# Last layer's FFN: token-major down projection accumulated in PSUM, with the final norm, residual and output rewritten to match

A Trainium2 kernel in Tile, reviewed for correctness before it was run.

## The reference

~~~python
import jax
import jax.numpy as jnp
from jax import lax
import numpy as np
D_MODEL = 1024
BATCH = 1
SEQ = 256
DEPTH = 2
GRID_W = 64
CTX_LEN = 256
HEAD_DIM = 64
N_BRANCH = 4
BRANCH_W = 256
MLA_HEADS = 4
MLA_NOPE = 64
MLA_ROPE = 32
MLA_V = 64
MLA_Q_RANK = 256
MLA_KV_RANK = 256
ML_HEADS = 4
ML_HEAD_DIM = 64
ML_CHUNK = 128
WG_HEADS = 4
WG_KV_HEADS = 2
WINDOW = 128
Q_BLOCK = 128
FN_GROUPS = 4
FN_GROUP_W = 64
D_FF = 2816
ROPE_BASE = 10000.0
EPS = 1e-6
IN_SPLITS = (MLA_Q_RANK, MLA_KV_RANK, MLA_ROPE,
             ML_HEADS * ML_HEAD_DIM, ML_HEADS * ML_HEAD_DIM, ML_HEADS * ML_HEAD_DIM, ML_HEADS * ML_HEAD_DIM, 4 * ML_HEADS,
             WG_HEADS * HEAD_DIM, WG_KV_HEADS * HEAD_DIM, WG_KV_HEADS * HEAD_DIM,
             FN_GROUPS * FN_GROUP_W)
D_IN = sum(IN_SPLITS)
kernel_name = "hybrid_dit_mla_mlstm_swa_fnet"
def rmsnorm(x, g):
    x32 = x.astype(jnp.float32)
    y = x32 * lax.rsqrt(jnp.mean(x32 * x32, axis=-1, keepdims=True) + EPS)
    return (y * g.astype(jnp.float32)).astype(x.dtype)
def split_cols(u, sizes):
    idx = [int(i) for i in np.cumsum(sizes)[:-1]]
    return jnp.split(u, idx, axis=-1)
def to_heads(u, n_heads):
    b, n, _ = u.shape
    return u.reshape(b, n, n_heads, -1).transpose(0, 2, 1, 3)
def from_heads(y):
    b, h, n, d = y.shape
    return y.transpose(0, 2, 1, 3).reshape(b, n, h * d)
def axial_rope(x, row, col):
    d = x.shape[-1]
    half = d // 2
    nf = half // 2
    inv = ROPE_BASE ** (-jnp.arange(nf, dtype=jnp.float32) / nf)
    ang_r = row.astype(jnp.float32)[:, None] * inv
    ang_c = col.astype(jnp.float32)[:, None] * inv
    def rot(xh, ang):
        x1, x2 = xh[..., :nf], xh[..., nf:]
        cos, sin = jnp.cos(ang), jnp.sin(ang)
        return jnp.concatenate([x1 * cos - x2 * sin, x1 * sin + x2 * cos], axis=-1)
    x32 = x.astype(jnp.float32)
    out = jnp.concatenate([rot(x32[..., :half], ang_r), rot(x32[..., half:], ang_c)], axis=-1)
    return out.astype(x.dtype)
def dwconv3(x, w):
    xp = jnp.pad(x, ((0, 0), (1, 1), (0, 0)))
    return xp[:, :-2] * w[0] + xp[:, 1:-1] * w[1] + xp[:, 2:] * w[2]
def softmax_attend(q, k, v, scale):
    s = jnp.einsum('bhqd,bhkd->bhqk', q, k).astype(jnp.float32) * scale
    p = jax.nn.softmax(s, axis=-1).astype(v.dtype)
    return jnp.einsum('bhqk,bhkd->bhqd', p, v)
def blocked_dense_attend(q, k, v, scale):
    b, h, n, d = q.shape
    nb = n // Q_BLOCK
    qb = q.reshape(b, h, nb, Q_BLOCK, d).transpose(2, 0, 1, 3, 4)
    out = lax.map(lambda qi: softmax_attend(qi, k, v, scale), qb)
    return out.transpose(1, 2, 0, 3, 4).reshape(b, h, n, -1)
def window_attend(q, k, v, kc, vc, sink):
    b, hq, n, d = q.shape
    hkv = k.shape[1]
    g = hq // hkv
    nb = n // Q_BLOCK
    scale = d ** -0.5
    qb = q.reshape(b, hkv, g, nb, Q_BLOCK, d)
    def band(t):
        tp = jnp.pad(t, ((0, 0), (0, 0), (WINDOW, WINDOW), (0, 0))).reshape(b, hkv, nb + 2, Q_BLOCK, d)
        return jnp.concatenate([tp[:, :, :-2], tp[:, :, 1:-1], tp[:, :, 2:]], axis=3)
    kb, vb = band(k), band(v)
    blk = jnp.arange(nb)[:, None, None]
    qpos = blk * Q_BLOCK + jnp.arange(Q_BLOCK)[None, :, None]
    kpos = blk * Q_BLOCK - WINDOW + jnp.arange(3 * Q_BLOCK)[None, None, :]
    valid = (jnp.abs(kpos - qpos) <= WINDOW) & (kpos >= 0) & (kpos < n)
    s_loc = jnp.einsum('bhgnqd,bhnkd->bhgnqk', qb, kb).astype(jnp.float32) * scale
    s_loc = jnp.where(valid, s_loc, -jnp.inf)
    s_ctx = jnp.einsum('bhgnqd,bhcd->bhgnqc', qb, kc).astype(jnp.float32) * scale
    c_len = kc.shape[2]
    s_sink = jnp.broadcast_to(sink.astype(jnp.float32).reshape(1, hkv, g, 1, 1, 1), (b, hkv, g, nb, Q_BLOCK, 1))
    p = jax.nn.softmax(jnp.concatenate([s_sink, s_ctx, s_loc], axis=-1), axis=-1).astype(v.dtype)
    out = (jnp.einsum('bhgnqc,bhcd->bhgnqd', p[..., 1:1 + c_len], vc)
           + jnp.einsum('bhgnqk,bhnkd->bhgnqd', p[..., 1 + c_len:], vb))
    return out.reshape(b, hq, n, d)
def ctx_sink_attend(q, kc, vc, sink):
    b, hq, c_len, d = q.shape
    hkv = kc.shape[1]
    g = hq // hkv
    qg = q.reshape(b, hkv, g, c_len, d)
    s = jnp.einsum('bhgqd,bhkd->bhgqk', qg, kc).astype(jnp.float32) * d ** -0.5
    s_sink = jnp.broadcast_to(sink.astype(jnp.float32).reshape(1, hkv, g, 1, 1), (b, hkv, g, c_len, 1))
    p = jax.nn.softmax(jnp.concatenate([s_sink, s], axis=-1), axis=-1)[..., 1:].astype(vc.dtype)
    return jnp.einsum('bhgqk,bhkd->bhgqd', p, vc).reshape(b, hq, c_len, d)
def mla_q(cq, g_qa, w_uq, pos):
    q = to_heads(rmsnorm(cq, g_qa) @ w_uq, MLA_HEADS)
    if pos is not None:
        q = jnp.concatenate([q[..., :MLA_NOPE], axial_rope(q[..., MLA_NOPE:], *pos)], axis=-1)
    return q
def mla_kv(ckv, kr, g_kva, w_ukv, pos):
    kv = to_heads(rmsnorm(ckv, g_kva) @ w_ukv, MLA_HEADS)
    k_nope, v = kv[..., :MLA_NOPE], kv[..., MLA_NOPE:]
    kr = kr[:, None]
    if pos is not None:
        kr = axial_rope(kr, *pos)
    k = jnp.concatenate([k_nope, jnp.broadcast_to(kr, k_nope.shape[:3] + (MLA_ROPE,))], axis=-1)
    return k, v
def mlstm_scan(q, k, v, log_i, log_f, state):
    bsz, nh, n, d = q.shape
    nc = n // ML_CHUNK
    def chunks(t):
        t = t.astype(jnp.float32)
        return jnp.moveaxis(t.reshape(t.shape[:2] + (nc, ML_CHUNK) + t.shape[3:]), 2, 0)
    tril = jnp.tril(jnp.ones((ML_CHUNK, ML_CHUNK), dtype=bool))
    def step(carry, xs):
        c_st, n_st, m_st = carry
        qc, kc, vc, li, lf = xs
        cum = jnp.cumsum(lf, axis=-1)
        log_d = jnp.where(tril, cum[..., :, None] - cum[..., None, :] + li[..., None, :], -jnp.inf)
        log_inter = cum + m_st[..., None]
        m_t = jnp.maximum(log_inter, jnp.max(log_d, axis=-1))
        w_intra = jnp.exp(log_d - m_t[..., None])
        w_inter = jnp.exp(log_inter - m_t)
        s = jnp.einsum('bhtd,bhsd->bhts', qc, kc) * w_intra
        num = jnp.einsum('bhts,bhse->bhte', s, vc) + w_inter[..., None] * jnp.einsum('bhtd,bhde->bhte', qc, c_st)
        den = jnp.sum(s, axis=-1) + w_inter * jnp.einsum('bhtd,bhd->bht', qc, n_st)
        h = num / jnp.maximum(jnp.abs(den), jnp.exp(-m_t))[..., None]
        c_last = cum[..., -1]
        log_w = c_last[..., None] - cum + li
        m_new = jnp.maximum(c_last + m_st, jnp.max(log_w, axis=-1))
        w = jnp.exp(log_w - m_new[..., None])
        decay = jnp.exp(c_last + m_st - m_new)
        c_new = decay[..., None, None] * c_st + jnp.einsum('bhs,bhsd,bhse->bhde', w, kc, vc)
        n_new = decay[..., None] * n_st + jnp.einsum('bhs,bhsd->bhd', w, kc)
        return (c_new, n_new, m_new), h
    xs = (chunks(q), chunks(k), chunks(v), chunks(log_i), chunks(log_f))
    state, h = lax.scan(step, state, xs)
    return jnp.moveaxis(h, 0, 2).reshape(bsz, nh, n, d).astype(q.dtype), state
def mlstm_prep(uq, uk, uv, ug, w_conv, b_gates):
    qk = jax.nn.silu(dwconv3(jnp.concatenate([uq, uk], axis=-1), w_conv))
    q, k = jnp.split(qk, 2, axis=-1)
    q = to_heads(q, ML_HEADS)
    k = to_heads(k, ML_HEADS) * ML_HEAD_DIM ** -0.5
    v = to_heads(uv, ML_HEADS)
    bsz, n, _ = ug.shape
    gt = (ug.astype(jnp.float32) + b_gates.astype(jnp.float32)).reshape(bsz, n, 4, ML_HEADS).transpose(2, 0, 3, 1)
    return q, k, v, gt[0], jax.nn.log_sigmoid(gt[1]), gt[2], jax.nn.log_sigmoid(gt[3])
def mlstm_branch(lat, ctx, w_conv, b_gates, ctx_out):
    uq, uk, uv, uo, ug = lat
    cq, ck, cv, co, cg = ctx
    q, k, v, i_f, f_f, i_b, f_b = mlstm_prep(uq, uk, uv, ug, w_conv, b_gates)
    qc, kc, vc, ic_f, fc_f, ic_b, fc_b = mlstm_prep(cq, ck, cv, cg, w_conv, b_gates)
    bsz = q.shape[0]
    zero = (jnp.zeros((bsz, ML_HEADS, ML_HEAD_DIM, ML_HEAD_DIM), jnp.float32),
            jnp.zeros((bsz, ML_HEADS, ML_HEAD_DIM), jnp.float32),
            jnp.zeros((bsz, ML_HEADS), jnp.float32))
    flip = lambda t: jnp.flip(t, axis=2)
    hc_f, st_f = mlstm_scan(qc, kc, vc, ic_f, fc_f, zero)
    h_f, _ = mlstm_scan(q, k, v, i_f, f_f, st_f)
    hc_b, st_b = mlstm_scan(flip(qc), flip(kc), flip(vc), flip(ic_b), flip(fc_b), zero)
    h_b, _ = mlstm_scan(flip(q), flip(k), flip(v), flip(i_b), flip(f_b), st_b)
    y = jax.nn.sigmoid(uo) * from_heads(h_f + flip(h_b))
    if not ctx_out:
        return y, None
    yc = jax.nn.sigmoid(co) * from_heads(hc_f + flip(hc_b))
    return y, yc
def fourier_mix(u):
    bsz, n, _ = u.shape
    z = jnp.fft.fftn(u.astype(jnp.float32).reshape(bsz, n, FN_GROUPS, FN_GROUP_W), axes=(1, 3), norm="ortho")
    return jnp.real(z).reshape(bsz, n, FN_GROUPS * FN_GROUP_W).astype(u.dtype)
def merge(h, ys, w_gate, b_gate, w_branch, w_out):
    acc = jax.nn.sigmoid(h @ w_gate[0] + b_gate[0]) * (ys[0] @ w_branch[0])
    for s in range(1, N_BRANCH):
        acc = acc + jax.nn.sigmoid(h @ w_gate[s] + b_gate[s]) * (ys[s] @ w_branch[s])
    return acc @ w_out
def token_mixer(h, hc, lp, row, col, ctx_out):
    u = split_cols(h @ lp["w_in"], IN_SPLITS)
    uc = split_cols(hc @ lp["w_in"], IN_SPLITS)
    pos = (row, col)
    scale_a = (MLA_NOPE + MLA_ROPE) ** -0.5
    qa = mla_q(u[0], lp["g_qa"], lp["w_uq"], pos)
    ka, va = mla_kv(u[1], u[2], lp["g_kva"], lp["w_ukv"], pos)
    kca, vca = mla_kv(uc[1], uc[2], lp["g_kva"], lp["w_ukv"], None)
    ya = from_heads(blocked_dense_attend(qa, jnp.concatenate([kca, ka], axis=2),
                                         jnp.concatenate([vca, va], axis=2), scale_a))
    yb, ybc = mlstm_branch(tuple(u[3:8]), tuple(uc[3:8]), lp["w_ml_conv"], lp["b_ml_gates"], ctx_out)
    qw = axial_rope(to_heads(u[8], WG_HEADS), row, col)
    kw = axial_rope(to_heads(u[9], WG_KV_HEADS), row, col)
    vw = to_heads(u[10], WG_KV_HEADS)
    kcw, vcw = to_heads(uc[9], WG_KV_HEADS), to_heads(uc[10], WG_KV_HEADS)
    yc = from_heads(window_attend(qw, kw, vw, kcw, vcw, lp["wg_sink"]))
    yd = fourier_mix(u[11])
    y = merge(h, [ya, yb, yc, yd], lp["w_gate"], lp["b_gate"], lp["w_branch"], lp["w_out"])
    if not ctx_out:
        return y, None
    yca = from_heads(softmax_attend(mla_q(uc[0], lp["g_qa"], lp["w_uq"], None), kca, vca, scale_a))
    ycc = from_heads(ctx_sink_attend(to_heads(uc[8], WG_HEADS), kcw, vcw, lp["wg_sink"]))
    ycd = fourier_mix(uc[11])
    y_ctx = merge(hc, [yca, ybc, ycc, ycd], lp["w_gate"], lp["b_gate"], lp["w_branch"], lp["w_out"])
    return y, y_ctx
def conv_ffn(h, w_up, w_conv, b_conv, w_down):
    a, v = jnp.split(h @ w_up, 2, axis=-1)
    a = dwconv3(a, w_conv) + b_conv
    return (jax.nn.silu(a) * v) @ w_down
def setup_inputs(seed: int = 0) -> dict:
    key = jax.random.key(seed)
    ks = jax.random.split(key, 32)
    f32 = jnp.float32
    L, D = DEPTH, D_MODEL
    def nrm(k, shape, scale=1.0):
        return jax.random.normal(k, shape, f32) * scale
    def gain(k, shape):
        return 1.0 + nrm(k, shape, 0.05)
    f_bias = jnp.linspace(3.0, 6.0, ML_HEADS, dtype=f32)
    b_ml_gates = jnp.concatenate([
        nrm(ks[14], (L, ML_HEADS), 0.1),
        f_bias + nrm(ks[15], (L, ML_HEADS), 0.1),
        nrm(ks[16], (L, ML_HEADS), 0.1),
        f_bias + nrm(ks[17], (L, ML_HEADS), 0.1)], axis=-1)
    return {
        "x": nrm(ks[0], (BATCH, SEQ, D)),
        "c": nrm(ks[1], (BATCH, D)),
        "ctx": nrm(ks[2], (BATCH, CTX_LEN, D)),
        "c_ctx": nrm(ks[3], (D,)),
        "w_mod": nrm(ks[4], (L, D, 6 * D), 0.5 * D ** -0.5),
        "b_mod": nrm(ks[5], (L, 6 * D), 0.02),
        "g_pre_mix": gain(ks[6], (L, D)),
        "g_post_mix": gain(ks[7], (L, D)),
        "g_pre_ffn": gain(ks[8], (L, D)),
        "g_post_ffn": gain(ks[9], (L, D)),
        "w_in": nrm(ks[10], (L, D, D_IN), D ** -0.5),
        "g_qa": gain(ks[11], (L, MLA_Q_RANK)),
        "w_uq": nrm(ks[12], (L, MLA_Q_RANK, MLA_HEADS * (MLA_NOPE + MLA_ROPE)), MLA_Q_RANK ** -0.5),
        "g_kva": gain(ks[13], (L, MLA_KV_RANK)),
        "w_ukv": nrm(ks[18], (L, MLA_KV_RANK, MLA_HEADS * (MLA_NOPE + MLA_V)), MLA_KV_RANK ** -0.5),
        "w_ml_conv": nrm(ks[19], (L, 3, 2 * ML_HEADS * ML_HEAD_DIM), 3 ** -0.5),
        "b_ml_gates": b_ml_gates,
        "wg_sink": nrm(ks[20], (L, WG_HEADS), 0.5),
        "w_gate": nrm(ks[21], (L, N_BRANCH, D, D), D ** -0.5),
        "b_gate": nrm(ks[22], (L, N_BRANCH, D), 0.02),
        "w_branch": nrm(ks[23], (L, N_BRANCH, BRANCH_W, D), BRANCH_W ** -0.5),
        "w_out": nrm(ks[24], (L, D, D), D ** -0.5),
        "w_up": nrm(ks[25], (L, D, 2 * D_FF), D ** -0.5),
        "w_ffn_conv": nrm(ks[26], (L, 3, D_FF), 3 ** -0.5),
        "b_ffn_conv": nrm(ks[27], (L, D_FF), 0.02),
        "w_down": nrm(ks[28], (L, D_FF, D), D_FF ** -0.5),
    }
def reference(x, c, ctx, c_ctx, w_mod, b_mod, g_pre_mix, g_post_mix, g_pre_ffn, g_post_ffn,
              w_in, g_qa, w_uq, g_kva, w_ukv, w_ml_conv, b_ml_gates, wg_sink,
              w_gate, b_gate, w_branch, w_out, w_up, w_ffn_conv, b_ffn_conv, w_down):
    n = x.shape[1]
    rows = n // GRID_W
    row = jnp.repeat(jnp.arange(rows, dtype=jnp.int32), GRID_W)
    col = jnp.tile(jnp.arange(GRID_W, dtype=jnp.int32), rows)
    xc = ctx
    for l in range(DEPTH):
        ctx_out = l < DEPTH - 1
        mod = jax.nn.silu(c) @ w_mod[l] + b_mod[l]
        mod_c = jax.nn.silu(c_ctx) @ w_mod[l] + b_mod[l]
        sh1, sc1, g1, sh2, sc2, g2 = jnp.split(mod[:, None, :], 6, axis=-1)
        shc1, scc1, gc1, shc2, scc2, gc2 = jnp.split(mod_c, 6, axis=-1)
        lp = {"w_in": w_in[l], "g_qa": g_qa[l], "w_uq": w_uq[l], "g_kva": g_kva[l], "w_ukv": w_ukv[l],
              "w_ml_conv": w_ml_conv[l], "b_ml_gates": b_ml_gates[l], "wg_sink": wg_sink[l],
              "w_gate": w_gate[l], "b_gate": b_gate[l], "w_branch": w_branch[l], "w_out": w_out[l]}
        h = rmsnorm(x, g_pre_mix[l]) * (1 + sc1) + sh1
        hc = rmsnorm(xc, g_pre_mix[l]) * (1 + scc1) + shc1
        y, y_ctx = token_mixer(h, hc, lp, row, col, ctx_out)
        x = x + g1 * rmsnorm(y, g_post_mix[l])
        h2 = rmsnorm(x, g_pre_ffn[l]) * (1 + sc2) + sh2
        x = x + g2 * rmsnorm(conv_ffn(h2, w_up[l], w_ffn_conv[l], b_ffn_conv[l], w_down[l]), g_post_ffn[l])
        if ctx_out:
            xc = xc + gc1 * rmsnorm(y_ctx, g_post_mix[l])
            hc2 = rmsnorm(xc, g_pre_ffn[l]) * (1 + scc2) + shc2
            xc = xc + gc2 * rmsnorm(conv_ffn(hc2, w_up[l], w_ffn_conv[l], b_ffn_conv[l], w_down[l]), g_post_ffn[l])
    return x
_drawn_inputs = setup_inputs
def setup_inputs(seed=0):
    import zlib
    import numpy as np
    out = dict(_drawn_inputs(seed))
    spreads = {}
    factors = {'g_post_ffn': 2.732,
     'g_qa': 8.0,
     'g_kva': 8.0,
     'wg_sink': 8.0,
     'b_gate': 8.0,
     'b_ffn_conv': 7.67}
    for name, (base, spread) in spreads.items():
        noise = np.random.default_rng([zlib.crc32(name.encode()), seed]).standard_normal(out[name].shape)
        drawn = base * np.exp(spread * noise) if base else spread * noise
        out[name] = jnp.asarray(drawn.astype(out[name].dtype))
    for name, factor in factors.items():
        out[name] = (out[name] * factor).astype(out[name].dtype)
    return out
~~~

## The kernel before

This version passed the check below.

Parts that the change does not touch are left out, as marked.

~~~python
from contextlib import ExitStack, nullcontext
from itertools import chain
import numpy as np
import concourse.bass as bass
import concourse.tile as tile
from concourse import mybir
from concourse._compat import with_exitstack
F32 = mybir.dt.float32
F32R = mybir.dt.float32r
BF16 = mybir.dt.bfloat16
I32 = mybir.dt.int32
AF = mybir.ActivationFunctionType
ALU = mybir.AluOpType
AX = mybir.AxisListType
D = 1024
KT = D // 128
SEQ = 256
CTX = 256
T = CTX + SEQ
NT = T // 128
L = 2
D_FF = 2816
NF = D_FF // 128
GRID_W = 64
EPS = 1e-6
BIG = 1e30
MLA_SCALE = 96.0 ** -0.5
WG_SCALE = 0.125
V_BMOD, V_GPRE, V_GPOST, V_GPREF, V_GPOSTF = 0, 48, 56, 64, 72
V_GQA, V_GKVA, V_MLCONV, V_BGATE = 80, 82, 84, 96
V_FCONV, V_FB, V_MLB, V_SINK, V_N = 128, 194, 216, 232, 236
C_ID, C_ONE, C_DFT, C_CC, C_CS = 0, 128, 256, 768, 896
C_WCOS, C_WSIN, C_MCOS, C_MSIN = 1024, 1280, 1536, 1792
C_TU, C_TL, C_K = 2048, 2176, 2304
C_MASK, C_N = 2304, 2816
WMAX = 1024
FG = (8, 7, 7)
NA, NB = 432, 256
KA, KB = 2, 4
AHEAD = 2
LOOK = 2
HOLD = (1, 3)
def constants():
    c = np.zeros((128, C_N), np.float64)
    i = np.arange(128)
    c[:, C_ID:C_ID + 128] = np.eye(128)
    c[:, C_ONE:C_ONE + 128] = 1.0
    n = np.arange(256)
    ang = 2 * np.pi * ((n[:, None] * n[None, :]) % 256) / 256
    dft = np.concatenate([np.cos(ang)[:, 0:129], np.sin(ang)[:, 1:128]], 1) / 16
    c[:, C_DFT:C_DFT + 512] = dft.reshape(2, 128, 256).transpose(1, 0, 2).reshape(128, 512)
    m = np.arange(64)
    ang = 2 * np.pi * ((m[:, None] * m[None, :]) % 64) / 64
    for g in range(2):
        s = slice(64 * g, 64 * g + 64)
        c[s, C_CC + 64 * g:C_CC + 64 * g + 64] = np.cos(ang) / 8
        c[s, C_CS + 64 * g:C_CS + 64 * g + 64] = -np.sin(ang) / 8
    row, col = (n // GRID_W).astype(np.float32), (n % GRID_W).astype(np.float32)
    def tables(nf):
        inv = (np.float32(10000.0) ** (-np.arange(nf, dtype=np.float32) / np.float32(nf))).astype(np.float32)
        cos, sin = [], []
        for pos in (row, col):
            a = (inv[:, None] * pos[None, :]).astype(np.float32)
            cos += [np.cos(a.astype(np.float64))] * 2
            sin += [-np.sin(a.astype(np.float64)), np.sin(a.astype(np.float64))]
        return np.concatenate(cos), np.concatenate(sin)
    wc, ws = tables(16)
    mc, msn = tables(8)
    for g in range(2):
        c[64 * g:64 * g + 64, C_WCOS:C_WCOS + 256] = wc
        c[64 * g:64 * g + 64, C_WSIN:C_WSIN + 256] = ws
    for g in range(2):
        c[64 * g:64 * g + 32, C_MCOS:C_MCOS + 256] = mc
# ... lines 74 to 80 left out
def fm(a):
    return np.swapaxes(a.reshape(a.shape[:-1] + (-1, 128)), -1, -2)
def tiles_fm(w):
    l, k, m = w.shape
    return w.reshape(l, k // 128, 128, m // 128, 128).transpose(0, 3, 2, 1, 4).reshape(l, m // 128, 128, -1)
def pack(x, c, ctx, c_ctx, w_mod, b_mod, g_pre_mix, g_post_mix, g_pre_ffn, g_post_ffn,
         w_in, g_qa, w_uq, g_kva, w_ukv, w_ml_conv, b_ml_gates, wg_sink,
         w_gate, b_gate, w_branch, w_out, w_up, w_ffn_conv, b_ffn_conv, w_down):
    A = {}
    A["x"] = np.concatenate([ctx[0], x[0]], 0).T.reshape(KT, 128, T).transpose(1, 0, 2)
    A["c"] = np.stack([fm(c[0]), fm(c_ctx)], -1).reshape(128, 16)
    A["consts"] = constants()
    w = w_mod.reshape(L, KT, 128, 48, 4, 32)
    w = np.concatenate([w[:, :, :, a:b] for a, b in [(i + j, i + j + 2) for i in (0, 2, 4, 6) for j in (0, 8)] + [(16, 48)]], 3).reshape(L, KT, 128, 6, 8, 4, 32)
    A["wmod"] = w.transpose(0, 3, 1, 2, 5, 4, 6).reshape(L, 6, KT, 128, 1024)
    w = w[0].reshape(KT // 2, 2, 128, 6, 2, 4, 4, 32)[:, :, :, 0:2]
    A["wmod0"] = w.transpose(3, 4, 0, 2, 1, 6, 5, 7).reshape(2, 2, KT // 2, 128, 1024)
    gates = np.concatenate([b_ml_gates[:, 0:4], b_ml_gates[:, 8:12], b_ml_gates[:, 4:8], b_ml_gates[:, 12:16]], 1)
    A["vecs"] = np.concatenate([
        fm(b_mod), fm(g_pre_mix), fm(g_post_mix), fm(g_pre_ffn), fm(g_post_ffn), fm(g_qa), fm(g_kva),
        fm(w_ml_conv).transpose(0, 2, 1, 3).reshape(L, 128, 12),
        fm(b_gate).transpose(0, 2, 1, 3).reshape(L, 128, 32),
        fm(w_ffn_conv).transpose(0, 2, 1, 3).reshape(L, 128, 3 * NF), fm(b_ffn_conv),
        np.broadcast_to(gates[:, None], (L, 128, 16)), np.broadcast_to(wg_sink[:, None], (L, 128, 4))], 2)
    assert A["vecs"].shape[2] == V_N
    o = np.cumsum([0, 256, 256, 32, 256, 256, 256, 256, 16, 256, 128, 128, 256])
    seg = [w_in[:, :, o[i]:o[i + 1]] for i in range(12)]
    wq = seg[8]
    fmc = np.concatenate([seg[0], seg[1], seg[3], seg[4], seg[6],
                          wq[:, :, 0:64], wq[:, :, 128:192], wq[:, :, 64:128], wq[:, :, 192:256], seg[9]], 2)
    A["win"] = tiles_fm(fmc)
    g = seg[7]
    g = np.concatenate([g[:, :, 0:4], g[:, :, 8:12], g[:, :, 4:8], g[:, :, 12:16]], 2)
    for n, t in (("wta", np.concatenate([seg[5], seg[10], g, seg[2]], 2)), ("wtb", seg[11])):
        A[n] = t.reshape(L, KT, 128, -1).transpose(0, 2, 1, 3).reshape(L, 128, -1)
    q = w_uq.reshape(L, 2, 128, 4, 96)
    zz = np.zeros((L, 2, 128, 32), w_uq.dtype)
    heads = []
    for h in range(4):
        nope, rope = q[:, :, :, h, :64], q[:, :, :, h, 64:]
        heads.append(np.concatenate([nope, rope, zz] if h % 2 == 0 else [rope, zz, nope], 3))
    A["wuq"] = np.stack(heads, 1).transpose(0, 3, 1, 2, 4).reshape(L, 128, 1024)
    kv = w_ukv.reshape(L, 2, 128, 4, 128)
    A["wukv"] = np.concatenate([kv[..., :64].reshape(L, 2, 128, 256), kv[..., 64:].reshape(L, 2, 128, 256)], 3) \
        .transpose(0, 2, 1, 3).reshape(L, 128, 1024)
    A["wgate"] = tiles_fm(w_gate.transpose(0, 2, 1, 3).reshape(L, D, 4 * D))
    A["wbr"] = w_branch.reshape(L, 4, 2, 128, 2, 512).transpose(0, 1, 4, 3, 2, 5).reshape(L, 4, 2, 128, 1024)
    A["wout"] = tiles_fm(w_out)
    up = tiles_fm(w_up).reshape(L, 2, NF, 128, 1024)
    A["wup"] = up.transpose(0, 2, 1, 3, 4)
    A["wdn"] = tiles_fm(w_down)
    return {k: np.ascontiguousarray(v) for k, v in A.items()}
class Net:
    def __init__(self, ctx, tc, A, dbg=None):
        self.tc, self.nc, self.A, self.dbg = tc, tc.nc, A, dbg
        pool = lambda n, **k: ctx.enter_context(tc.tile_pool(name=n, **k))
        self.cp = pool("cp", bufs=1)
        self.wp = pool("wp", bufs=3)
        self.up = pool("up", bufs=16)
        self.hp = pool("hp", bufs=16)
        self.tp = pool("tp", bufs=6)
        self.sp = pool("sp", bufs=3)
        self.dp = pool("dp", bufs=2, space=bass.MemoryType.DRAM)
        self.ps = pool("ps", bufs=4, space=bass.MemoryType.PSUM)
        self.n = 0
    def nm(self, s):
        self.n += 1
        return f"{s}_{self.n}"
    def u(self, shape, dt=F32):
        return self.up.tile([128] + list(shape), dt, tag="u", name=self.nm("u"))
    def t2(self, shape, dt=F32, tag="t2", bufs=None):
        tag = {"kwg": "kr", "P": "pp", "PT": "pp", "ytm": "pp", "dg": "pp", "yt": "pp", "cv": "pp"}.get(tag, tag)
        bufs = {"t2": 8, "rs": 2, "kr": 2, "pp": 5, "tg": 2}[tag]
        return self.tp.tile([128] + list(shape), dt, tag=tag, name=self.nm(tag), bufs=bufs)
    def sm(self, shape, tag, dt=F32, bufs=3):
        return self.sp.tile([128] + list(shape), dt, tag=tag, name=self.nm(tag), bufs=bufs)
    def pg(self, shape):
        return self.ps.tile([128] + list(shape), F32, tag="g", name=self.nm("pg"), bufs=3)
    def pa(self, shape):
        return self.ps.tile([128] + list(shape), F32, tag="a", name=self.nm("pa"), bufs=5)
    def pf(self, shape):
        self.turn = not getattr(self, "turn", False)
        return self.pa(shape) if self.turn else self.pg(shape)
    def weights(self, src, cols, ahead=False):
        return self.parts(self.staged(src, cols), cols, ahead)
    def staged(self, src, cols):
        st = self.wp.tile([128, WMAX], F32, tag="st", name=self.nm("st"))
        self.nc.sync.dma_start(out=st[:, :cols], in_=src)
        return st
    def parts(self, st, cols, ahead=False):
# ... lines 171 to 173 left out
        else:
            hi = self.wp.tile([128, WMAX], F32R, tag="wh", name=self.nm("wh"))
            lo = self.wp.tile([128, WMAX], F32R, tag="wl", name=self.nm("wl"))
        nc.scalar.copy(hi[:, :cols], st[:, :cols])
        nc.vector.tensor_tensor(lo[:, :cols], st[:, :cols], hi.bitcast(F32)[:, :cols], op=ALU.subtract)
        return hi, lo
    def stream(self, srcs):
        first = [self.staged(*s) for s in srcs[:LOOK + 1]]
        yield
        got = [self.parts(t, n) for t, (_, n) in zip(first, srcs)]
        yield
        for i in range(len(srcs)):
            while len(got) < min(i + 1 + LOOK, len(srcs)):
                got.append(self.weights(*srcs[len(got)]))
            yield got[i]
    def mm3_steps(self, out, pairs, n=None):
        mm = self.nc.tensor.matmul
        n = n or len(pairs)
        for i, (ah, al, bh, bl) in enumerate(pairs):
            mm(out, ah, bh, start=i == 0, stop=False)
            mm(out, ah, bl, start=False, stop=False)
            mm(out, al, bh, start=False, stop=i == n - 1)
            yield 3 * bh.shape[-1]
    def mm3(self, out, pairs):
        for _ in self.mm3_steps(out, pairs):
            pass
    def gemm_steps(self, out, w, x, cols, k0=0, m=128, ms=128, off=0):
        wh, wl = w
        pairs = []
        for k, (xh, xl) in enumerate(x):
            s = slice(off + (k0 + k) * ms, off + (k0 + k) * ms + m)
            pairs.append((wh[:, s], wl[:, s], xh[:, cols], xl[:, cols]))
        return self.mm3_steps(out, pairs)
    def gemm(self, *args, **kw):
        for _ in self.gemm_steps(*args, **kw):
            pass
    def fill(self, us):
        self.owed = min(self.owed, 0) + us * 2400
        while self.owed > 0 and self.fillers:
            try:
                self.owed -= next(self.fillers[0])
            except StopIteration:
                self.fillers.pop(0)
    def finish(self, f):
        while f in self.fillers:
            self.fill(1)
        self.owed = 0
    def gemm_tm(self, outs, x, ws, n, kg):
        steps = []
        for tt, out in outs:
            cols = slice(tt * 128, tt * 128 + 128)
            pairs = []
            for k, (xh, xl) in enumerate(x):
                s = slice((k % kg) * n, (k % kg) * n + n)
                pairs.append((k // kg, s, xh[:, cols], xl[:, cols]))
            steps.append(self.mm3_steps(out, ((xh, xl, ws[i][0][:, s], ws[i][1][:, s]) for i, s, xh, xl in pairs), len(pairs)))
        return zip(*steps, strict=True)
    def split(self, hi, lo, src, scale=None):
        nc = self.nc
        if scale is None:
            nc.scalar.copy(hi, src)
            nc.vector.tensor_tensor(lo, src, hi.bitcast(F32), op=ALU.subtract)
        else:
            nc.scalar.activation(hi, src, AF.Copy, scale=scale)
            nc.vector.scalar_tensor_tensor(lo, src, scale, hi.bitcast(F32), op0=ALU.mult, op1=ALU.subtract)
    def stack_q(self, dst, src, cols):
        nc = self.nc
        for i in range(2):
            own, oth = slice(64 * i, 64 * i + 64), slice(64 - 64 * i, 128 - 64 * i)
            nc.scalar.copy(dst[own, i, cols], src[own, cols])
            nc.vector.tensor_tensor(dst[oth, i, cols], src[own, cols], dst.bitcast(F32)[own, i, cols], op=ALU.subtract)
    def stack_k(self, hi, lo, src, cols):
        nc = self.nc
        for i in range(2):
# ... lines 248 to 250 left out
            nc.vector.tensor_tensor(lo[own, cols], src[own, cols], hi.bitcast(F32)[own, i, cols], op=ALU.subtract)
    def rsqrt(self, v, room=()):
        nc = self.nc
        room = iter(room)
# ... lines 255 to 315 left out
    def new_pair(self):
        return tuple(self.hp.tile([128, T], F32R, tag="h", name=self.nm(n)) for n in ("hh", "hl"))
    def new_h(self):
        return [self.new_pair() for _ in range(KT)]
    def modulate(self, h, m, segs, r, Am, Bm, vector=False):
        for _ in self.modulate_steps(h, m, segs, r, Am, Bm, vector):
            pass
    def modulate_steps(self, h, m, segs, r, Am, Bm, vector=False):
        nc = self.nc
        oc = self.span(segs)
# ... lines 326 to 367 left out
    def unfold(self, r, o):
        J = r.shape[-1]
        self.nc.vector.transpose(o.rearrange("p (j r) -> p j r", r=32), r.unsqueeze(2).to_broadcast([128, J, 32]))
    def post_end(self, segs, more, room=()):
# ... lines 372 to 375 left out
        J = w // 32
# ... lines 377 to 394 left out
        with self.in_order():
# ... lines 396 to 405 left out
            self.unfold(self.rsqrt(v2, [lambda: self.unfold(r, self.rb[:, oc]), *room]), self.rx[:, oc])
    def closing(self, ws, product, segs, G, more):
        self.rb, self.rx = (self.t2([T], tag="rs") for _ in range(2))
        for i, seg in enumerate(segs):
# ... lines 410 to 434 left out
    def residual(self, m, segs):
        self.scale(m, segs)
        self.add(m, segs)
    def in_order(self):
        return self.tc.manual_schedule(engines={mybir.EngineType.DVE})
    def span(self, segs):
        return slice(segs[0][0].start, segs[-1][0].stop)
    def xcols(self, m, oc):
        return self.x[m][:, oc.start - self.xc0:oc.stop - self.xc0]
    def streams(self, c0):
        return [(slice(s, s + 256), 1 if s == 0 else 0) for s in (0, 256) if s >= c0]
    def load_x(self, c0, queue=None):
# ... lines 447 to 458 left out
    def start(self):
        nc, A = self.nc, self.A
        self.k = self.cp.tile([128, C_K], F32, tag="k", name="k")
        self.vec = [self.cp.tile([128, V_N], F32, tag=f"vec{l}", name=f"vec{l}") for l in range(L)]
        cin = self.cp.tile([128, 16], F32, tag="cin", name="cin")
        self.xms = self.cp.tile([128, T // 32], F32, tag="xms", name="xms")
        self.cs = self.cp.tile([128, KT, 32], F32, tag="cs", name="cs")
# ... lines 466 to 472 left out
        self.col = self.cp.tile([128, 2, 32], F32, tag="col", name="col")
# ... lines 474 to 478 left out
    def start2(self):
# ... lines 480 to 485 left out
        self.sel = self.cp.tile([128, 8], F32R, tag="sel", name="sel")
# ... lines 487 to 489 left out
        self.idb = self.cp.tile([128, 128], BF16, tag="idb", name="idb")
        self.masks = self.cp.tile([128, 4, 128], BF16, tag="masks", name="masks")
# ... lines 492 to 495 left out
    def mod_rounds(self, l, rounds, queue, vector=(), parts=1):
        nc = self.nc
        if rounds[0] == 0:
            self.mods[l] = self.cp.tile([128, 48, 2], F32, tag=f"mod{l}", name=f"mod{l}")
# ... lines 500 to 554 left out
    def gain(self, l, seg, vcol, plus_one, name, ms=(0, KT), o=None):
        nc = self.nc
        if o is None:
            o = self.cp.tile([128, KT, 2], F32, tag=f"{name}{l}", name=f"{name}{l}")
# ... lines 559 to 566 left out
        return o
    def shift(self, l, seg):
        return self.mods[l][:, seg * 8:seg * 8 + 8]
    def rope(self, dst, src, cos, sin, perm):
        nc = self.nc
        n = dst.shape[0]
# ... lines 573 to 585 left out
    def win_steps(self, l, t, h, cols):
# ... lines 587 to 589 left out
        return ps
    def tm_weights(self, l, i, ahead=False):
        name, n, kg, i = ("wta", NA, KA, i) if i < 4 else ("wtb", NB, KB, i - 4)
        return self.weights(self.A[name][l][:, kg * i * n:kg * (i + 1) * n], kg * n, ahead)
# ... lines 594 to 597 left out
    def token_major(self, l, h, c0):
        nc = self.nc
        self.vml = self.u([NT, 4, 65])
        self.vwg = self.cp.tile([128, NT, 2, 64], F32, tag="vwg", name=self.nm("vwg"))
        self.gt = self.cp.tile([128, NT, 16], F32, tag="gt", name=self.nm("gt"))
# ... lines 603 to 649 left out
    def chain(self, ins, prev):
        if prev is not None:
            self.tc.add_manual_dep(ins.ins if hasattr(ins, "ins") else ins, prev, mybir.DependencyInfo(
# ... lines 653 to 672 left out
    def attend(self, tts, score, v_of, scale, y, room, lead, sinks=None, masks=None):
        nc = self.nc
        def scores(tt, h):
            n = T if tt >= 2 else CTX
            S = self.pa([T])
# ... lines 678 to 690 left out
            P = self.t2([T], tag="P")
# ... lines 692 to 699 left out
        def turn(tt, h, S, P):
# ... lines 701 to 703 left out
            PT = self.t2([T], tag="PT")
# ... lines 705 to 746 left out
    def mla(self, l, h, c0):
# ... lines 748 to 774 left out
        K = [self.u([2, T]) for _ in range(2)]
        V = self.u([NT, 4, 64])
# ... lines 777 to 793 left out
        Q = [self.u([2, T]) for _ in range(2)]
# ... lines 795 to 811 left out
    def window_qk(self, l, h, c0):
# ... lines 813 to 823 left out
        KH, KL = self.u([2, T], F32R), self.t2([T], F32R, tag="kwg")
        ps = yield from self.win_steps(l, 12, h, allc)
        self.stack_k(KH, KL, roped(ps, 0), allc)
        Q = [self.u([2, T], F32R) for _ in range(2)]
# ... lines 828 to 831 left out
    def window(self, l, h, c0):
        nc = self.nc
        Q, KH, KL = self.wqk
# ... lines 835 to 844 left out
        return y
    def conv3(self, dst, ps, segs, w, bias=None):
        nc = self.nc
        kw = {} if bias is None else {"bias": bias}
# ... lines 849 to 855 left out
    def mlstm_gates(self, l):
        nc = self.nc
        sm = lambda tag: self.cp.tile([128, NT, 8], F32, tag=tag, name=self.nm(tag))
# ... lines 859 to 897 left out
        MM = self.u([2, T])
        M = [MM[0:8, d] for d in range(2)]
# ... lines 900 to 911 left out
        P = self.u([2, T], F32R)
# ... lines 913 to 920 left out
        E = sm("gE")
        nc.scalar.activation(E, m, AF.Exp, scale=-1.0)
        return b, P, E
    def mlstm_qk(self, l, h, c0):
# ... lines 925 to 927 left out
        Q, KH, KL = [], [], None
        segs_q = [cs for cs, _ in self.streams(c0)]
        segs_k = [cs for cs, _ in self.streams(0)]
        for i in range(4):
# ... lines 932 to 939 left out
            if i == 2:
                KL = self.u([2, T], F32R)
# ... lines 942 to 957 left out
    def mlstm(self, l, h, c0):
# ... lines 959 to 970 left out
        def decays(hd):
            if ctx_out:
                W = [[self.u([2, T])] for _ in range(2)]
# ... lines 974 to 976 left out
            else:
                W = [self.u([NT, T - c0]) for _ in range(2)]
# ... lines 979 to 1021 left out
        def values(hd, W):
            parts = []
            for d in range(2):
                O = self.pa([NT, 65])
# ... lines 1026 to 1048 left out
        Q, KH, KL = self.mlqk
        room = (4.0, 0.8, 2.0) if ctx_out else (2.0, 0.4, 1.5)
        self.fill(3)
        W = decays(0)
        for hd in range(4):
# ... lines 1054 to 1059 left out
            if hd < 3:
                W = decays(hd + 1) if ctx_out else W2
            norms(hd, parts)
        self.fillers.append(self.window_qk(l, h, c0))
        self.fill(room[2])
        y = self.newy()
        for tt in range(q0, NT):
            self.to_fm(ytm[:, tt], tt, y, mul=self.og)
            self.fill(1)
        self.finish(self.fillers[-1])
        return y
    def merge(self, l, s, h, y, c0, first):
# ... lines 1072 to 1075 left out
        for m in range(KT):
            w = self.weights(self.A["wgate"][l, s * KT + m], 1024)
            if m % 4 == 0:
                wb = self.weights(self.A["wbr"][l, s, m // 4], 1024)
            pg = self.pg([T])
            yield from self.gemm_steps(pg[:, oc], w, h, oc)
            tg = self.t2([T], tag="tg", bufs=2)
            nc.scalar.activation(tg[:, oc], pg[:, oc], AF.Tanh, scale=0.5, bias=hb[:, s * KT + m:s * KT + m + 1])
            self.between()
            pp = self.pg([T])
            yield from self.gemm_steps(pp[:, oc], wb, yy, oc, ms=512, off=128 * (m % 4))
            final = s == 2 and c0 > 0
            with self.in_order() if final and m == KT - 1 else nullcontext():
                if first:
                    nc.vector.scalar_tensor_tensor(self.acc[:, m, oc], tg[:, oc], 1.0, pp[:, oc], op0=ALU.add, op1=ALU.mult)
                else:
                    nc.vector.scalar_tensor_tensor(tg[:, oc], tg[:, oc], 1.0, pp[:, oc], op0=ALU.add, op1=ALU.mult)
                    nc.vector.tensor_tensor(self.acc[:, m, oc], self.acc[:, m, oc], tg[:, oc], op=ALU.add)
                if final:
                    self.halve(h, m, c0)
            if final and m in (0, 1, 3, 5):
                self.first_weights(l, (0, 1, 3, 5).index(m))
    def mixer(self, l, h, c0):
        nc = self.nc
        oc = slice(c0, T)
        self.acc = self.cp.tile([128, KT, T], F32, tag="acc", name=self.nm("acc"))
        self.hb = self.sm([32], "hb")
        nc.vector.tensor_scalar(self.hb, self.vec[l][:, V_BGATE:V_BGATE + 32], 0.5, None, op0=ALU.mult)
        self.token_major(l, h, c0)
        yf, ya = self.mla(l, h, c0)
        self.fillers += [self.mlstm_og(l, h, c0), self.merge(l, 0, h, ya, c0, False)]
        ym = self.mlstm(l, h, c0)
        self.fillers.append(self.merge(l, 1, h, ym, c0, False))
        yw = self.window(l, h, c0)
        self.fillers.append(self.merge(l, 2, h, yw, c0, False))
        self.finish(self.fillers[-1])
        if self.dbg:
            for n, y in (("yf", yf), ("ya", ya), ("ym", ym), ("yw", yw)):
                for i, p in enumerate("hl"):
                    self.dbg(f"{n}{p}{l}", y[i].bitcast(F32)[:, :, oc])
        if c0 > 0:
# ... lines 1117 to 1121 left out
    def halve(self, al, m, c0):
        n = slice(0, T - c0)
        self.split(al[m][0][:, n], al[m][1][:, n], self.acc[:, m, c0:], scale=0.5)
    def project(self, l, al, c0, G, load):
        segs = self.streams(c0)
        oc = slice(c0, T)
        room = 4 if c0 == 0 else 6
        ws = []
        def product(ps, m, w, cs):
            return self.gemm_steps(ps[:, cs], w, al, slice(cs.start - c0, cs.stop - c0))
        product.direct = True
        for m in range(KT):
            w = self.weights(self.A["wout"][l, m], 1024)
            if m >= KT - room:
                load()
            i = KT - 2 - 2 * AHEAD
            if c0 == 0 and i <= m < KT - 2:
                self.first_weights(l, m - i)
            if m < KT - HOLD[len(segs) - 1]:
                ps = self.pf([T])
                for _ in product(ps, m, w, oc):
                    pass
                self.post_tile(ps, m, segs, G, True)
            else:
                ws.append((m, w))
        self.closing(ws, product, segs, G, True)
    def first_weights(self, l, i):
        if i == 0:
            self.ahead = [[] for _ in range(AHEAD)]
        self.ahead[i // 2].append(self.weights(self.A["wup"][l, i // 2, i % 2], 1024, True))
    def ffn_up(self, l, h, j, g, segs):
        nc = self.nc
        vec = self.vec[l]
        oc = slice(segs[0].start, segs[-1].stop)
        if j == 0:
            self.first = [[self.pf([T]) for _ in w] for w in self.ahead]
            for cs in segs:
                steps = [self.gemm_steps(p[:, cs], w, h, cs) for ps, ws in zip(self.first, self.ahead) for p, w in zip(ps, ws)]
                for _ in zip(*steps, strict=True):
                    pass
        if j < AHEAD:
            pa, pv = self.first[j]
        else:
            p = []
            for i in range(2):
                w = next(self.ws)
                p.append(self.pf([T]))
                self.gemm(p[i][:, oc], w, h, oc)
            pa, pv = p
        cv = self.t2([T], tag="cv")
        self.conv3(cv, pa, segs, [vec[:, V_FCONV + NF * i + j:V_FCONV + NF * i + j + 1] for i in range(3)],
                   bias=vec[:, V_FB + j:V_FB + j + 1])
        nc.scalar.activation(cv[:, oc], cv[:, oc], AF.Silu)
        nc.vector.tensor_tensor(cv[:, oc], cv[:, oc], pv[:, oc], op=ALU.mult)
        self.split(g[:, 0, oc], g[:, 1, oc], cv[:, oc])
    def ffn_weights(self, l):
        j0 = 0
        srcs = []
        for n in FG:
            srcs += [(self.A["wup"][l, j, i], 1024) for j in range(max(j0, AHEAD), j0 + n) for i in range(2)]
            srcs += [(self.A["wdn"][l, m][:, 128 * j0:128 * (j0 + n)], 128 * n) for m in range(KT)]
            j0 += n
        self.ws = self.stream(srcs)
        next(self.ws)
    def ffn(self, l, h, c0, more):
        nc = self.nc
        oc = slice(c0, T)
        segs = [cs for cs, _ in self.streams(c0)]
        self.acc = self.cp.tile([128, KT, T], F32, tag="acc", name=self.nm("acc"))
        j0 = 0
        for n in FG:
            g = []
            for j in range(j0, j0 + n):
                g.append(self.u([2, T], F32R))
                self.ffn_up(l, h, j, g[-1], segs)
                self.fill(0.5)
            if j0 + n == NF:
                if self.fillers:
                    self.finish(self.fillers[-1])
                G = self.gain(l, 5, V_GPOSTF, False, "G2")
            if j0 + n == NF:
                self.load_x(c0)
            x = [(t[:, 0], t[:, 1]) for t in g]
            def product(ps, m, w, cs):
                yield from self.gemm_steps(ps[:, cs], w, x, cs)
                y = self.acc[:, m, cs]
                if j0 == 0:
                    nc.scalar.copy(y, ps[:, cs])
                else:
                    nc.vector.tensor_tensor(y, y, ps[:, cs], op=ALU.add)
            product.direct = False
            final = j0 + n == NF
            ws, steps, open_ms = [], [], []
            for m in range(KT):
                w = next(self.ws)
                if not final or m < KT - HOLD[len(segs) - 1]:
                    open_ms.append(m)
                    steps.append(product(self.pf([T]), m, w, oc))
                    if c0 > 0 and m == 0:
                        continue
                    for _ in zip(*steps, strict=True):
                        pass
                    if m in (2, 5):
                        self.fill(0.5)
                    for i in open_ms:
                        if final:
                            self.post_tile(self.acc[:, i], i, self.streams(c0), G, more)
                    steps, open_ms = [], []
                else:
                    ws.append((m, w))
            if final and more:
                self.wtm = [self.tm_weights(l + 1, i, True) for i in range(2)]
            if final:
                self.closing(ws, product, self.streams(c0), G, more)
            j0 += n
    def between(self, n=1):
        for _ in range(n):
            while self.queue:
                try:
                    next(self.queue[0])
                    break
                except StopIteration:
                    self.queue.pop(0)
    def run(self):
        nc = self.nc
        self.start()
        self.queue, self.fillers, self.owed, self.mods = [], [], 0, {}
        part = self.squares(self.x, slice(0, T))
        ps = self.pa([T])
        for i, p in enumerate(part):
            nc.tensor.matmul(ps, self.one, p, start=i == 0, stop=i == len(part) - 1)
        nc.vector.tensor_scalar(self.xms, self.fold(ps, T), 1.0 / D, EPS, op0=ALU.mult, op1=ALU.add)
        rb = self.t2([T], tag="rs")
        self.unfold(self.rsqrt(self.xms), rb)
        h = self.new_h()
        A = None
        self.wtm = []
        mod, load = self.mod_rounds(0, (0, 1), nc.sync, parts=2)
        for _ in range(KT // 2):
            load()
        after = ((), (7,), (3, 7), (3, 7, 7))
        for q in range(4):
            self.wtm += [self.tm_weights(0, i, i >= 3) for i in ((0,), (1,), (2,), (3, 4))[q]]
            for k in range(KT):
                next(mod)
                for _ in range(after[q].count(k)):
                    next(self.tm_steps)
            ms = (2 * q, 2 * q + 2)
            A, B = self.gain(0, 1, V_GPRE, True, "A1", ms, A), self.shift(0, 0)
            for m in range(*ms):
                self.modulate(h, m, self.streams(0), rb, A, B, True)
            if q == 0:
                self.tm_start(h, NT)
# ... lines 1275 to 1277 left out
        for l in range(L):
            last = l == L - 1
            c0 = CTX if last else 0
            if self.dbg:
                for k in range(KT):
                    self.dbg(f"hh{l}_{k}", h[k][0].bitcast(F32))
            if last:
                mod, load = self.mod_rounds(1, (4,), nc.gpsimd)
                self.queue = [mod]
            later, self.load = self.mod_rounds(1, (5,) if last else (0, 1, 3), nc.sync, () if last else (1, 3))
            al = self.mixer(l, h, c0)
            while self.queue:
                self.between()
            self.fillers = [later]
            if not last:
                self.fillers.append(self.mod_rounds(0, (5,), nc.sync, (5,))[0])
            with self.tc.manual_schedule(engines={mybir.EngineType.SP}):
                h = self.channel(l, al, c0, self.load)
    def channel(self, l, al, c0, load):
        nc = self.nc
        last = l == L - 1
        segs = self.streams(c0)
        G = self.gain(l, 2, V_GPOST, False, "G1")
        self.load_x(c0)
        self.project(l, al, c0, G, load)
        self.ffn_weights(l)
        h = self.new_h()
        self.xd = self.dp.tile([128, KT, T], F32, tag="xd", name=self.nm("xd"))
        A, B = self.gain(l, 4, V_GPREF, True, "A2"), self.shift(l, 3)
        for seg in segs:
            open_steps = []
            with self.in_order() if last else nullcontext():
                if last:
                    self.post_end([seg], True, [lambda f=f, m=m: f(m, [seg]) for m in range(2) for f in (self.scale, self.add)])
                    self.fill(1.5)
                for m in range(KT):
                    if seg is not segs[-1] and m == 4:
                        self.post_end(segs[1:], True)
                    if m >= (2 if last else 4) or not last and seg is segs[-1]:
                        self.residual(m, [seg])
                    open_steps.append(self.modulate_steps(h, m, [seg], self.rx, A, B, last and m < 2))
                    next(open_steps[-1])
                    while len(open_steps) > (1 if last and m < KT - 1 else 0):
                        next(open_steps.pop(0), None)
                    if seg is segs[-1]:
                        self.spill(m, c0, c0)
        next(self.ws)
        self.ffn(l, h, c0, not last)
        if last:
            self.post_end(segs, False)
            oc = self.span(segs)
            rb = self.rb[:, oc].unsqueeze(1)
            n = 2
            for m in range(0, KT, n):
                acc = self.acc[:, m:m + n, oc]
                x = self.xt[m // 4][:, m % 4:m % 4 + n]
                nc.vector.tensor_tensor(acc, acc, rb.to_broadcast([128, n, SEQ]), op=ALU.mult)
                nc.vector.tensor_tensor(x, x, acc, op=ALU.add)
                nc.sync.dma_start(out=self.A["out"][m:m + n].rearrange("m p t -> p m t"), in_=x)
            return None
        mod, load = self.mod_rounds(1, (2,), nc.sync)
        self.fillers = [mod]
        load()
        h = self.new_h()
        A, B = self.gain(l + 1, 1, V_GPRE, True, "A1"), self.shift(l + 1, 0)
        self.xd = self.dp.tile([128, KT, T], F32, tag="xd", name=self.nm("xd"))
        for seg in segs:
            for m in range(KT):
                if seg is not segs[-1] and m == 4:
                    self.post_end(segs[1:], True)
                if seg is segs[-1] or m >= 4:
                    self.residual(m, [seg])
                self.modulate(h, m, [seg], self.rx, A, B)
                if seg is segs[-1]:
                    self.spill(m, c0, CTX)
                i = ({2: 2, 5: 3} if seg is segs[0] else {1: 4}).get(m)
                if i:
                    self.wtm.append(self.tm_weights(l + 1, i))
        self.tm_start(h, 2)
        for _ in range(2 * KT):
            next(self.tm_steps)
        self.finish(self.fillers[-1] if self.fillers else None)
        return h
@with_exitstack
def tile_net(ctx: ExitStack, tc: tile.TileContext, A, dbg=None):
    with tc.manual_schedule(engines={mybir.EngineType.PE}):
        Net(ctx, tc, A, dbg).run()
def kernel(**inputs):
    import concourse.bacc as bacc
    from concourse.bass_utils import run_bass_kernel_spmd
    arrays = pack(**{k: np.asarray(v) for k, v in inputs.items()})
    nc = bacc.Bacc("TRN2", target_bir_lowering=False, num_devices=1)
    A = {k: nc.dram_tensor(k, v.shape, mybir.dt.from_np(v.dtype), kind="ExternalInput").ap() for k, v in arrays.items()}
    A["out"] = nc.dram_tensor("out", (KT, 128, SEQ), F32, kind="ExternalOutput").ap()
    with tile.TileContext(nc) as tc:
        tile_net(tc, A)
    r = run_bass_kernel_spmd(nc, [arrays], core_ids=[0])
    out = r.results[0]["out"]
    return np.ascontiguousarray(out.reshape(D, SEQ).T[None])
~~~

## The change

For the last layer, the down projection of the FFN is turned round so that gated activations are the stationary operand and rows of `w_down` stream past. All 22 feature blocks then accumulate directly in four PSUM banks, and the down product trails the up product by `LAG` blocks. Tokens now lie on partitions, so the closing RMS norm is a per-partition scalar and the output leaves as `[SEQ, D]`. The residual stays in SBUF and is transposed on the PE together with the gain row, which removes the last spill and reload of x.

~~~diff
--- before.py
+++ after.py
@@ -39,8 +39,9 @@
 KA, KB = 2, 4
 AHEAD = 2
 LOOK = 2
 HOLD = (1, 3)
+LAG = 3
 def constants():
     c = np.zeros((128, C_N), np.float64)
     i = np.arange(128)
     c[:, C_ID:C_ID + 128] = np.eye(128)
@@ -127,9 +128,10 @@
     A["wbr"] = w_branch.reshape(L, 4, 2, 128, 2, 512).transpose(0, 1, 4, 3, 2, 5).reshape(L, 4, 2, 128, 1024)
     A["wout"] = tiles_fm(w_out)
     up = tiles_fm(w_up).reshape(L, 2, NF, 128, 1024)
     A["wup"] = up.transpose(0, 2, 1, 3, 4)
-    A["wdn"] = tiles_fm(w_down)
+    A["wdn"] = tiles_fm(w_down[:L - 1])
+    A["wdt"] = w_down[L - 1].reshape(NF, 128, D)
     return {k: np.ascontiguousarray(v) for k, v in A.items()}
 class Net:
     def __init__(self, ctx, tc, A, dbg=None):
         self.tc, self.nc, self.A, self.dbg = tc, tc.nc, A, dbg
@@ -1164,9 +1166,9 @@
         else:
             p = []
             for i in range(2):
                 w = next(self.ws)
-                p.append(self.pf([T]))
+                p.append((self.pa, self.pg)[i]([T]) if len(segs) == 1 else self.pf([T]))
                 self.gemm(p[i][:, oc], w, h, oc)
             pa, pv = p
         cv = self.t2([T], tag="cv")
         self.conv3(cv, pa, segs, [vec[:, V_FCONV + NF * i + j:V_FCONV + NF * i + j + 1] for i in range(3)],
@@ -1176,9 +1178,16 @@
         self.split(g[:, 0, oc], g[:, 1, oc], cv[:, oc])
     def ffn_weights(self, l):
         j0 = 0
         srcs = []
-        for n in FG:
+        if l == L - 1:
+            for j in range(NF):
+                if j >= AHEAD:
+                    srcs += [(self.A["wup"][l, j, i], 1024) for i in range(2)]
+                if j >= LAG:
+                    srcs.append((self.A["wdt"][j - LAG], D))
+            srcs += [(self.A["wdt"][j], D) for j in range(NF - LAG, NF)]
+        for n in FG if l < L - 1 else ():
             srcs += [(self.A["wup"][l, j, i], 1024) for j in range(max(j0, AHEAD), j0 + n) for i in range(2)]
             srcs += [(self.A["wdn"][l, m][:, 128 * j0:128 * (j0 + n)], 128 * n) for m in range(KT)]
             j0 += n
         self.ws = self.stream(srcs)
@@ -1233,8 +1242,66 @@
                 self.wtm = [self.tm_weights(l + 1, i, True) for i in range(2)]
             if final:
                 self.closing(ws, product, self.streams(c0), G, more)
             j0 += n
+    def rows_of(self, dst, srcs):
+        for i in range(0, len(srcs), 4):
+            ps = self.pg([T])
+            for j, t in enumerate(srcs[i:i + 4]):
+                self.nc.tensor.transpose(ps[:, j * 128:j * 128 + 128], t, self.ident)
+            self.nc.scalar.copy(dst[:, i * 128:i * 128 + 512], ps)
+    def ffn_last(self, l, h, c0):
+        nc = self.nc
+        segs = [cs for cs, _ in self.streams(c0)]
+        nt = (T - c0) // 128
+        if self.fillers:
+            self.finish(self.fillers[-1])
+        G = self.gain(l, 5, V_GPOSTF, False, "G2")
+        g, O = [], []
+        def down(j, w, tt, i):
+            out, ts, cs = O[tt][i], slice(c0 + tt * 128, c0 + tt * 128 + 128), slice(512 * i, 512 * i + 512)
+            (gh, gl), (wh, wl) = (g[j][:, k, ts] for k in range(2)), w
+            mm = nc.tensor.matmul
+            mm(out, gh, wh[:, cs], start=j == 0, stop=False)
+            mm(out, gh, wl[:, cs], start=False, stop=False)
+            mm(out, gl, wh[:, cs], start=False, stop=j == NF - 1)
+        for j in range(NF):
+            g.append(self.u([2, T], F32R))
+            self.ffn_up(l, h, j, g[-1], segs)
+            if j in (4, 6):
+                if j == 4:
+                    xr = []
+                xr.append(self.u([D]))
+                self.rows_of(xr[-1], [x[:, 128 * len(xr) - 128:128 * len(xr)] for x in self.x])
+            if j == 8:
+                gr = self.u([D])
+                self.rows_of(gr, [G[:, m, 0:1].to_broadcast([128, 128]) for m in range(KT)])
+            if j >= LAG:
+                if j == LAG:
+                    O += [[self.pa([T]) for _ in range(D // 512)] for _ in range(nt)]
+                w = next(self.ws)
+                for tt in range(nt):
+                    for i in range(D // 512):
+                        down(j - LAG, w, tt, i)
+        ws = [next(self.ws) for _ in range(LAG)]
+        with self.in_order():
+            for tt in range(nt):
+                v, s = self.sm([1], "nv", bufs=1), self.sm([2], "ss")
+                y = []
+                for i in range(D // 512):
+                    for j, w in enumerate(ws):
+                        down(NF - LAG + j, w, tt, i)
+                    y.append(self.t2([T]))
+                    nc.scalar.activation(self.t2([T]), O[tt][i], AF.Square, accum_out=s[:, i:i + 1])
+                    nc.vector.tensor_tensor(y[i], O[tt][i], gr[:, 512 * i:512 * i + 512], op=ALU.mult)
+                    if i == 0:
+                        nc.vector.tensor_scalar(v, s[:, 0:1], 1.0 / D, EPS, op0=ALU.mult, op1=ALU.add)
+                nc.vector.scalar_tensor_tensor(v, s[:, 1:2], 1.0 / D, v, op0=ALU.mult, op1=ALU.add)
+                r = self.rsqrt(v)
+                for i in range(D // 512):
+                    cs = slice(512 * i, 512 * i + 512)
+                    nc.vector.scalar_tensor_tensor(y[i], y[i], r, xr[tt][:, cs], op0=ALU.mult, op1=ALU.add)
+                    nc.sync.dma_start(out=self.A["out"][tt * 128:tt * 128 + 128, cs], in_=y[i])
     def between(self, n=1):
         for _ in range(n):
             while self.queue:
                 try:
@@ -1318,24 +1385,15 @@
                     open_steps.append(self.modulate_steps(h, m, [seg], self.rx, A, B, last and m < 2))
                     next(open_steps[-1])
                     while len(open_steps) > (1 if last and m < KT - 1 else 0):
                         next(open_steps.pop(0), None)
-                    if seg is segs[-1]:
+                    if seg is segs[-1] and not last:
                         self.spill(m, c0, c0)
         next(self.ws)
-        self.ffn(l, h, c0, not last)
         if last:
-            self.post_end(segs, False)
-            oc = self.span(segs)
-            rb = self.rb[:, oc].unsqueeze(1)
-            n = 2
-            for m in range(0, KT, n):
-                acc = self.acc[:, m:m + n, oc]
-                x = self.xt[m // 4][:, m % 4:m % 4 + n]
-                nc.vector.tensor_tensor(acc, acc, rb.to_broadcast([128, n, SEQ]), op=ALU.mult)
-                nc.vector.tensor_tensor(x, x, acc, op=ALU.add)
-                nc.sync.dma_start(out=self.A["out"][m:m + n].rearrange("m p t -> p m t"), in_=x)
+            self.ffn_last(l, h, c0)
             return None
+        self.ffn(l, h, c0, True)
         mod, load = self.mod_rounds(1, (2,), nc.sync)
         self.fillers = [mod]
         load()
         h = self.new_h()
@@ -1367,10 +1425,10 @@
     from concourse.bass_utils import run_bass_kernel_spmd
     arrays = pack(**{k: np.asarray(v) for k, v in inputs.items()})
     nc = bacc.Bacc("TRN2", target_bir_lowering=False, num_devices=1)
     A = {k: nc.dram_tensor(k, v.shape, mybir.dt.from_np(v.dtype), kind="ExternalInput").ap() for k, v in arrays.items()}
-    A["out"] = nc.dram_tensor("out", (KT, 128, SEQ), F32, kind="ExternalOutput").ap()
+    A["out"] = nc.dram_tensor("out", (SEQ, D), F32, kind="ExternalOutput").ap()
     with tile.TileContext(nc) as tc:
         tile_net(tc, A)
     r = run_bass_kernel_spmd(nc, [arrays], core_ids=[0])
     out = r.results[0]["out"]
-    return np.ascontiguousarray(out.reshape(D, SEQ).T[None])
+    return np.ascontiguousarray(out.reshape(1, SEQ, D))
~~~

## The check

The check is the build for the chip, then a run in the instruction-level simulator with its race detector on. The run must end, and the outputs must be finite and agree with the reference within bounds. The ways it can end:

A. it passes
B. a data race: two accesses to the same memory (SBUF, PSUM or DRAM) that nothing orders, a PSUM bank conflict among them
C. a semaphore race: a wait that different increments can meet, or an increment or clear that is not ordered with a wait and can change what the wait sees
D. deadlock or hang: instructions wait on each other for ever, whether the build finds the cycle, the simulator stops, or the run times out
E. NaN or inf turns up in an output or on the way
F. wrong values: finite, but they differ from the reference by more than the check allows
G. a read of memory that was never written or still holds another tile's data, or an access out of bounds
H. the build refuses the kernel: no space, an operand or instruction that the hardware rules do not allow, or a check of the builder such as low-precision accumulation
I. the chip stops the program with an error

## The review, before the run

**PSUM slots (highest risk).**
- Tag "a" has 5 slots and "g" has 3. At `j == LAG` the four `O` tiles take "a" slots until the end, leaving one.
- Up products with one segment use `(self.pa, self.pg)[i]`, so each trip needs one "a" and one "g". No `pf` call follows the allocation of `O`.
- "a" first writes run: two from `self.first`, one at j=2, one at j=3, then four for `O`. The `O` tiles need j=0..2 released. Those releases come from `conv3` and the gate product, which depend on nothing later in PE order.
- From j=4 the gemm waits for `conv3` of j-1. That is slow, but there is no cycle.
- `rows_of` takes two "g" tiles at j=4, 6 and 8. They wait for reads of earlier "g" tiles (at j=4 the `pv` reads of j-2 and j-1), whose PE work is already issued.

**Accumulation groups.** Each `O[tt][i]` is 512 fp32, a full bank. `start=j == 0` occurs once per tile and `stop=j == NF - 1` on its last matmul. The Trainium skill's PSUM page says a first matmul clears only its own bank, so four open groups do not disturb each other. The fp32 transposes go to other banks.

**Weight stream.** `ffn_weights` lists up pairs for j>=2, `wdt[j-3]` for j>=3, then blocks 19..21.
- `ffn_last` consumes in that order: two in `ffn_up`, one in `if j >= LAG`, three at the end. That is 40 + 22 = 62 on both sides.
- The final `ws` holds three hi/lo pairs, and `wh`/`wl` have three slots. `LOOK` cannot request a fourth because the list is exhausted.

**The "u" pool, 16 slots.**
- Early in `channel` the load appears to be 8 `ahead` tiles, 2 x tiles and 6 modulation loads, which matches `room = 6`.
- x now stays until j=6. `finish` drains the modulation before any `g` is written, and the `ahead` tiles go after the first gemms.
- Steady state is about four or five `g`, two x, two `xr` and one `gr`. Remaining modulation loads need only slots freed by earlier PE work.

**Layouts.**
- `g[j][:, k, ts]` starts at `c0`, inside the written columns.
- `wdt` is `[NF, 128, D]`, so `out[t, d]` is the right contraction.
- `wdn[:L - 1]` is now indexed only by layer 0.
- `len(xr)` is read after the append, giving columns 0:128 and then 128:256 of the 256-wide x.
- `G[:, m, 0:1]` is the latent stream. Transposing its broadcast gives the gain along the free axis on every partition.
- `rows_of` fills all 1024 columns, and the output needs only a reshape.

**Residual.** x is updated in place by `residual` and the two `add` entries of `room` before `ffn_last`. Dropping the spill loses nothing, because no reload follows. `modulate` runs before the spill in layer 0, so it evidently does not change x. The third `xd` tile is now unused, so it takes no data.

**Tail.**
- ACT's Square and DVE's multiply read the same `O` bank. The skill's PSUM page counts even two such reads as a collision, but Tile orders same-bank accesses.
- `s[:, 0:1]` and `s[:, 1:2]` are both written before use. v becomes s0/D + EPS + s1/D.
- `v` has one slot. DVE is in order, so its second first-write follows the reads by `rsqrt`.
- Eight "t2" tiles meet eight slots, and four of them are scratch.
- PE needs nothing from the tail, so the ordered DVE block cannot close a loop.

**Numerics.** The three-product hi/lo scheme is kept. Summing 66 matmuls in fp32 PSUM replaces partial sums in `acc`.

**Least trusted.** The code left out is the weak spot: `rsqrt` on a `[128, 1]` tile with its result passed whole as a scalar operand, `sm([1], "nv", bufs=1)` agreeing with any other use of that tag, and a zero-step AP as a transpose input. Each would show as a build refusal. Nothing visible contradicts them.

A 0.78, B 0.02, C 0.01, D 0.06, E 0.01, F 0.04, G 0.02, H 0.05, I 0.01

Forecast: A.

## The result

The version passed the check. It also gave the right result on a Trainium2 chip.

## Which parts matter

Each of these was run through the same check:

- the change without its part at lines 1322 to 1338 (from `if seg is segs[-1]:`) of the kernel before: was refused by the build ("StopIteration:  /   line 1431, in tile_net: Net(ctx, tc, A, dbg).run() /   line 1362, in run: h = self.channel(l, al, c0, self.load)")

## Why

The version passed the check and was right on a Trainium2 chip. The one run with a part left out bears on the weight stream. The other points rest on the code, and none of the other slips named below was run.

**Weight stream.** `ffn_weights` for the last layer lists 20 × 2 up blocks and 22 `wdt` blocks, 62 in all. `ffn_last` takes two per trip in `ffn_up` for j from 2 to 21, one under `if j >= LAG:` for j from 3 to 21, and three more in `ws = [next(self.ws) for _ in range(LAG)]`: 40 + 19 + 3 = 62, in the listed order. With the part in `channel` left out, the old `ffn` still ran. It wants 40 up blocks and 3 × 8 down blocks, 64. The build stopped with "StopIteration". By count, the 63rd request is the final group's m = 6; the message does not print that line. The producer and its consumer therefore had to change together.

**The three held weights.** `wp` has `bufs=3`, and the last three hi/lo pairs stay live together, because `for j, w in enumerate(ws):` repeats for every `tt` and `i`. LAG = 3 just fits. With LAG = 4, in code order, the fourth pair's copies come first, then the matmuls for tt = 0 that read all four pairs, and only later the first pair's last reader, at tt = 1, i = 1. The fourth copy would wait for the first pair's slot, whose release needs that last reader, which PE cannot reach before the tt = 0 matmul on the fourth pair. That is a deadlock (not run).

**PSUM slots.** Tag "a" has 5 slots. From the first up product until `O` it serves two tiles of `self.first`, one at j = 2 and one at j = 3; `O` adds four. That makes eight, so three must be released first. Their readers, in trips 0 to 2, depend on nothing later. One slot then stays for `pa`, given back by `conv3` each trip. If `O` needed five tiles, the next up product would have no slot until after `stop=j == NF - 1`, which lies behind it on PE (not run). A layer with all 512 tokens would need eight tiles, more than the tag holds, so the scheme as written does not fit layer 0.

**Accumulation.** Each `O[tt][i]` is 512 fp32 columns, one bank. `start=j == 0` falls on its first matmul only. The Trainium skill's PSUM page limits the clearing of accumulation state to the bank written, so the up products and transposes in other banks leave `O` alone.

**Residual and gain.** `xr` is built from `self.x` after `residual`, or for m = 0 and 1 the `scale` and `add` passed to `post_end`, has updated it, and Tile orders the transposes after those writes. Dropping `spill` is safe because `ffn_last` does not call `load_x`. Each column block of the transposed `G[:, m, 0:1].to_broadcast([128, 128])` repeats 128 gains on every partition, which matches tokens on partitions.

**Norm.** `v` becomes s0/D + EPS, then adds s1/D. Both columns of `s` are written by `accum_out=s[:, i:i + 1]` before they are read. Multiplying by `gr` before `r` does not disturb the sum, because Square reads `O` itself.

**Not settled.** The bodies of `rsqrt`, `load_x` and `mod_rounds` are left out, so the exact load on the 16 "u" slots is inferred. The numeric margin is not shown.

## On a chip

This version was run on a Trainium2 chip and gave the right result, so the question is closed for that run. In general a simulator pass leaves real engine timing open: the Trainium skill's PSUM page says two engines reading one bank and quadrant at once is an error on hardware. Here ACT's Square and DVE's multiply both read `O[tt][i]`, and they rest on Tile's ordering of same-bank accesses.

## The review in hindsight

The forecast was right. The step that decided most was the count "40 + 22 = 62 on both sides", taken together with the order of requests; the run with the old consumer agrees with it, since that consumer wants 64 and the build stopped. The slot count for tag "a", "two from `self.first`, one at j=2, one at j=3, then four for `O`", and the remark that three `ws` pairs meet three slots close the two likeliest deadlocks.

One small flaw: the "u" pool line lists two x tiles and `gr` as held together in "Steady state". The last read of `self.x` is at j = 6, and `gr` is built at j = 8, so they need not overlap. The listed total of nine or ten is under 16 even so, so the conclusion stands. Of the "Least trusted" items, the first two depend on lines left out above and the zero-step transpose input on a builder rule that is not printed, so naming them was fair.

## What to carry to other kernels

When a change rewrites a prefetch list, count the list and every request of its consumer, and compare the order too: here 62 against 64 was enough to stop the build. When accumulators stay open across a loop, subtract them from the tag's slots and check that every later trip can still obtain and release what remains. The Trainium skill's PSUM page adds a condition: two accumulation groups open in one bank and quadrant cannot both begin with a clearing matmul. Where groups open at the same time share one, check that no matmul after the first one issued there clears while they are open, and that the groups use disjoint columns.
